# A change to a kernel

A Trainium2 kernel in Tile for eight cores. Each change is traced through the code before it is run; then its result is given, and at the end why.

## The inputs

From the reference program:

~~~python
D_MODEL = 1024
BATCH = 1
SEQ = 256
DEPTH = 2
GRID_W = 64
N_FOURIER_GROUPS = 4
FOURIER_GROUP_DIM = D_MODEL // 8
FOURIER_WIDTH = N_FOURIER_GROUPS * FOURIER_GROUP_DIM
CHUNK = 128
N_GATE_GROUPS = 4
GATE_GROUP_DIM = D_MODEL // 8
GATE_WIDTH = N_GATE_GROUPS * GATE_GROUP_DIM
AB_IN_WIDTH = FOURIER_WIDTH + 2 * GATE_WIDTH
AB_OUT_WIDTH = FOURIER_WIDTH + GATE_WIDTH
HEAD_DIM = 128
N_HEADS = D_MODEL // HEAD_DIM
N_KV_HEADS = 2
KV_GROUP = N_HEADS // N_KV_HEADS
QKV_WIDTH = (N_HEADS + 2 * N_KV_HEADS) * HEAD_DIM
Q_BLOCK = 128
ROPE_THETA = 10000.0
ROPE_FREQS_PER_AXIS = HEAD_DIM // 4
D_FF = ((8 * D_MODEL // 3 + 255) // 256) * 256
EPS = 1e-6
N_EVEN = (DEPTH + 1) // 2
N_ODD = DEPTH // 2
kernel_name = "hybrid_fourier_gmlp_axial_gqa_macaron_encoder"
_drawn_inputs = setup_float32
def setup_float32(seed: int = 0) -> dict:
    key = jax.random.key(0)
    ks = jax.random.split(key, 24)
    f32 = jnp.float32
    def w(k, shape, fan_in):
        return jax.random.normal(k, shape, f32) * (fan_in ** -0.5)
    def gain(k, shape):
        return 1.0 + 0.02 * jax.random.normal(k, shape, f32)
    return {
        "x": jax.random.normal(ks[0], (BATCH, SEQ, D_MODEL), f32),
        "ffn1_norm": gain(ks[1], (DEPTH, D_MODEL)),
        "ffn1_w_gate": w(ks[2], (DEPTH, D_MODEL, D_FF), D_MODEL),
        "ffn1_w_up": w(ks[3], (DEPTH, D_MODEL, D_FF), D_MODEL),
        "ffn1_w_down": w(ks[4], (DEPTH, D_FF, D_MODEL), D_FF),
        "mix_norm": gain(ks[5], (DEPTH, D_MODEL)),
        "ab_w_in": w(ks[6], (N_EVEN, D_MODEL, AB_IN_WIDTH), D_MODEL),
        "ab_v_norm": gain(ks[7], (N_EVEN, N_GATE_GROUPS, GATE_GROUP_DIM)),
        "ab_w_s": w(ks[8], (N_EVEN, N_GATE_GROUPS, CHUNK, CHUNK), CHUNK),
        "ab_b_s": gain(ks[9], (N_EVEN, N_GATE_GROUPS, CHUNK)),
        "ab_w_out": w(ks[10], (N_EVEN, AB_OUT_WIDTH, D_MODEL), AB_OUT_WIDTH),
        "attn_w_qkv": w(ks[11], (N_ODD, D_MODEL, QKV_WIDTH), D_MODEL),
        "attn_q_norm": gain(ks[12], (N_ODD, HEAD_DIM)),
        "attn_k_norm": gain(ks[13], (N_ODD, HEAD_DIM)),
        "attn_w_o": w(ks[14], (N_ODD, N_HEADS * HEAD_DIM, D_MODEL), N_HEADS * HEAD_DIM),
        "ffn2_norm": gain(ks[15], (DEPTH, D_MODEL)),
        "ffn2_w_gate": w(ks[16], (DEPTH, D_MODEL, D_FF), D_MODEL),
        "ffn2_w_up": w(ks[17], (DEPTH, D_MODEL, D_FF), D_MODEL),
        "ffn2_w_down": w(ks[18], (DEPTH, D_FF, D_MODEL), D_FF),
        "final_norm": gain(ks[19], (D_MODEL,)),
    }
def setup_float32(seed=0):
    import zlib
    import numpy as np
    out = dict(_drawn_inputs(seed))
    spreads = {}
    factors = {'ffn1_norm': 4.815,
     'mix_norm': 3.323,
     'ab_v_norm': 7.763,
     'ab_b_s': 7.877,
     'attn_q_norm': 29.54,
     'attn_k_norm': 25.717,
     'ffn2_norm': 6.114,
     'final_norm': 8.028}
    for name, (base, spread) in spreads.items():
        noise = np.random.default_rng([zlib.crc32(name.encode()), seed]).standard_normal(out[name].shape)
        drawn = base * np.exp(spread * noise) if base else spread * noise
        out[name] = __import__('jax').numpy.asarray(drawn.astype(out[name].dtype))
    for name, factor in factors.items():
        out[name] = (out[name] * factor).astype(out[name].dtype)
    return out
def setup_inputs():
    return {k: jnp.asarray(v).astype(jnp.bfloat16) for k, v in setup_float32(0).items()}
~~~

## The kernel

This version passes the check below. Parts that the changes do not touch are left out, as marked.

~~~python
import numpy as np
import ml_dtypes
import concourse.bass as bass
import concourse.tile as tile
from concourse import mybir
ALL = ("core_a", "core_b", "hbm")
BF = mybir.dt.bfloat16
F32 = mybir.dt.float32
I32 = mybir.dt.int32
HF = mybir.dt.float16
ACT = mybir.ActivationFunctionType
ALU = mybir.AluOpType
AX = mybir.AxisListType
ENG = mybir.EngineType
P = 128
D = 1024
KT = 8
HS = 352
NS = 2
T = 256 // NS
TO = T // 8
W = KT * TO
EPS = 1e-6
PS = 1.0 / 64
# ... lines 25 to 27 left out
    for f in ("ffn1", "ffn2"):
        spec[f + "_w_gate"] = (None, None, ALL)
        spec[f + "_w_up"] = (None, None, ALL)
        spec[f + "_w_down"] = (None, ALL, None)
    spec["attn_w_o"] = (None, ALL, None)
    return spec
# ... lines 34 to 43 stand in the diff
    percore = np.zeros((8, P, 128))
    for r in range(8):
        h = r % 2
        percore[r] = np.concatenate([cd[:, h * 64:h * 64 + 64], sd[:, h * 64:h * 64 + 64]], 1)
    s = np.arange(256)
# ... lines 49 to 55 stand in the diff
    epsr[0] = epsr[0].astype(bf)
    epsr[1] = np.float32(EPS) - epsr[0]
    identb = np.concatenate([ident, epsr], 1)
# ... lines 59 to 65 stand in the diff
    small_np, big_np, percore_np, rope_np, ident_np = _tables()
    small_d = nc.inline_tensor(small_np, name="small_tab")
    big_d = nc.inline_tensor(big_np, name="big_tab")
    percore_d = nc.inline_tensor(percore_np, name="percore_tab")
    rope_d = nc.inline_tensor(rope_np, name="rope_tab")
    ident_d = nc.inline_tensor(ident_np, name="ident_tab")
    pid = nc.sync.partition_id()
    grp = pid // 2
    kv = pid // 4
    dma = nc.sync.dma_start
    adma = nc.scalar.dma_start
    with (
        tc.sbuf_pool(name="const", bufs=1) as cp,
        tc.sbuf_pool(name="wts", bufs=1) as wp,
# ... lines 80 to 82 left out
    ):
        rs_send = [[mp.tile([P, D], HF, name=f"rss{i}_{s}") for s in range(NS)] for i in range(2)] * 3
        rs_recv = [[mp.tile([P, D], HF, name=f"rsr{i}_{s}") for s in range(NS)] for i in range(6)]
        ag_send = [[mp.tile([P, W], HF, name=f"ags{i}_{s}") for s in range(NS)] for i in range(2)] * 3
        ag_recv = [mp.tile([P, NS, 8, KT, TO], HF, name=f"agr{i}") for i in range(5)]
        nr_send = [[mp.tile([P, TO], F32, name=f"nrs{i}_{s}") for s in range(NS)] for i in range(2)] * 3
        nr_recv = [mp.tile([P, NS, 8, TO], F32, name=f"nrr{i}") for i in range(5)]
        fin_send = [mp.tile([TO, D], HF, name=f"fs{s}") for s in range(NS)]
        fin_recv = [mp.tile([8 * TO, D], HF, name=f"fr{s}") for s in range(NS)]
        fr_send = [mp.tile([TO, 1], F32, name=f"frs{s}") for s in range(NS)]
# ... lines 93 to 100 stand in the diff
        V.memset(scr[:], 0.0)
# ... lines 102 to 109 stand in the diff
        xo = cp.tile([NS * TO, D], BF, name="xo")
        dma(out=xt[0][:], in_=ins["x"][0, 0:128, :])
        adma(out=identb[:], in_=ident_d[:, :])
        adma(out=rowg[:], in_=ins["ffn1_norm"].rearrange("l (j p) -> (l j) p", p=P))
        def ffn_tiles(name, l):
            g = wp.tile([P, KT, HS], BF, name=f"{name}g{l}")
            u = wp.tile([P, KT, HS], BF, name=f"{name}u{l}")
            d = wp.tile([P, 3, D], BF, name=f"{name}d{l}")
            V.memset(d[0:32, 2, :], 0.0)
            return g, u, d
        def ffn_pieces(tiles, name, l, hd):
            g, u, d = tiles
            out = []
            for t, n in ((g, "_w_gate"), (u, "_w_up")):
                src = ins[name + n][l].rearrange("(k p) m -> p k m", p=P)
                for k in range(0, KT, 2):
                    out.append((t[:, k:k + 2, :], src[:, k:k + 2, :], 0.55))
            ds_ = ins[name + "_w_down"][l]
            for m in range(2):
                for r in range(0, 128, hd):
                    out.append((d[r:r + hd, m, :], ds_[m * 128 + r:m * 128 + r + hd, :], 0.8 * hd / 128))
            out.append((d[32:128, 2, :], ds_[256:352, :], 0.6))
            return out
        f1l0 = ffn_tiles("ffn1", 0)
        for n, (o, i, _) in enumerate(ffn_pieces(f1l0, "ffn1", 0, 128)):
            if n == 8:
                dma(out=xt[1][:], in_=ins["x"][0, 128:256, :])
            dma(out=o, in_=i)
        dma(out=small[:], in_=small_d[:, :])
        for s in range(NS):
            dma(out=xo[s * TO:(s + 1) * TO, :], in_=ins["x"][0, bass.ds(pid * TO + s * T, TO), :])
        dma(out=rowg2[0:16, :], in_=ins["mix_norm"].rearrange("l (j p) -> (l j) p", p=P))
        dma(out=rowg2[16:32, :], in_=ins["ffn2_norm"].rearrange("l (j p) -> (l j) p", p=P))
        dma(out=rowg2[32:40, :], in_=ins["final_norm"].rearrange("(j p) -> j p", p=P))
        wf = wp.tile([P, KT, 128], BF, name="wf")
        wu = wp.tile([P, KT, 128], BF, name="wu")
        wv = wp.tile([P, KT, 128], BF, name="wv")
        wout = wp.tile([P, D], BF, name="wout")
        wsr = wp.tile([P, P], BF, name="wsr")
        wsT = wp.tile([P, P], HF, name="wsT")
        dmat = wp.tile([P, 128], HF, name="dmat")
        brow = wp.tile([1, P], BF, name="brow")
        vgain = wp.tile([P, P], BF, name="vgain")
        win = ins["ab_w_in"][0].rearrange("(k p) m -> p k m", p=P)
        V.memset(wu[:, :, 0:64], 0.0)
        V.memset(vgain[:, 0:64], 1.0)
        for k in (0, 4):
            dma(out=wv[:, k:k + 4, 64:128], in_=win[:, k:k + 4, bass.ds(pid * 64 + 1024, 64)])
            dma(out=wv[:, k:k + 4, 0:64], in_=win[:, k:k + 4, bass.ds(grp * 128 + 1088 - (pid % 2) * 64, 64)])
            dma(out=wu[:, k:k + 4, 64:128], in_=win[:, k:k + 4, bass.ds(pid * 64 + 512, 64)])
        for k in (0, 4):
            dma(out=wf[:, k:k + 4, :], in_=win[:, k:k + 4, bass.ds(grp * 128, 128)])
        dma(out=dmat[:], in_=percore_d[bass.ds(pid, 1), :, :].rearrange("o p q -> (o p) q"))
        dma(out=wsr[:], in_=ins["ab_w_s"][0, bass.ds(grp, 1), :, :].rearrange("o p q -> (o p) q"))
        dma(out=brow[:], in_=ins["ab_b_s"][0, bass.ds(grp, 1), :])
# ... lines 165 to 190 stand in the diff
        def release(us):
            while queue and us > 0:
                o, i, cost = queue.pop(0)
                first = o[0:1]
                while len(first.shape) > 2:
                    first = first[:, 0]
                if cost > 0.1:
                    nc.gpsimd.memset(first[:, 0:1], 0.0)
                dma(out=o, in_=i)
# ... lines 200 to 207 stand in the diff
        nc.vector.memset(ones_f[:], 1.0)
        epsm = identb[:, P:2 * P]
        mm = nc.tensor.matmul
        tr = nc.tensor.transpose
        prm = ps.tile([P, 512], F32, name="prm", tag="prm")
        pr_ = [prm[:, s * 144:s * 144 + W] for s in range(NS)]
        pm_ = [prm[:, s * 144 + W:s * 144 + W + TO] for s in range(NS)]
        def table(f):
            A.activation(scr[:], scr[:], f)
        def rsqrt(*jobs):
            ch = []
            for out, m, n, p in jobs:
                y, e, q = (ap.tile([P, n], F32, name=f"nw{z}{n}")[0:p, :] for z in "yeq")
                ch.append((out, m, y, e, q))
            for out, m, y, e, q in ch:
                V.tensor_scalar(y.bitcast(I32), m.bitcast(I32), -0.5, RS_K, ALU.mult, ALU.add)
            for out, m, y, e, q in ch:
                V.scalar_tensor_tensor(e, y, RS_S, m, ALU.mult, ALU.mult)
            for out, m, y, e, q in ch:
                V.tensor_tensor(e, e, y, ALU.mult)
            for out, m, y, e, q in ch:
                V.scalar_tensor_tensor(q, e, RS_A, e, ALU.add, ALU.mult)
            for out, m, y, e, q in ch:
                V.scalar_tensor_tensor(q, q, RS_B, e, ALU.add, ALU.mult)
            for out, m, y, e, q in ch:
                V.scalar_tensor_tensor(out, q, RS_C, y, ALU.add, ALU.mult)
        ident16 = cp.tile([P, P], HF, name="ident16")
        identf = cp.tile([P, P], F32, name="identf")
        gcol = cp.tile([P, 64], F32, name="gcol")
# ... lines 237 to 243 stand in the diff
        def v3(t):
            return t.rearrange("p (j t) -> p j t", j=KT)
        nsem = NS * 18
        shared = [t[:] for l in rs_recv for t in l] + [t[:] for t in ag_recv + nr_recv + fin_recv + fr_recv]
        with (
            tc.collective(replica_groups=[list(range(8))], shared_outs=shared, sems=nsem) as cc,
            tc.manual_schedule(engines={ENG.PE, ENG.Activation, ENG.DVE, ENG.Pool}),
        ):
# ... lines 252 to 256 left out
            def gather(dst, src, pat="R p f -> S p R f"):
                sem = sems.pop()
                inc = cc.remote_dma_broadcast_einops(dst, src, remote_sem=sem, repeat=pat)
                cc.wait_inc(sem, inc, acquire=[dst])
            def h_of(i, s, k):
                return h0[:, k, s * T:(s + 1) * T] if i is None else ag_recv[i][:, s, :, k, :]
            def r_of(i, s, n):
                r = rr0[:, s * T:(s + 1) * T] if i is None else nr_recv[i][:, s].rearrange("p r t -> p (r t)")
                return r.unsqueeze(1).to_broadcast([P, n, T])
            def proj(i, s, dst, w):
                vw = dst if i is None else dst.rearrange("p (r t) -> p r t", r=8)
                for k in range(KT):
                    mm(vw, lhsT=w(k), rhs=h_of(i, s, k), start=k == 0, stop=k == KT - 1)
            st = {}
            MC = (0, 128, 224)
            REL = {(i, s): (0, 0, 0) for i in range(6) for s in range(NS)}
# ... lines 273 to 275 left out
            REL[2, 0] = (1.1, 1.1, 1.1)
            REL[2, 1] = (1.1, 0.8, 0.8)
            REL[3, 0] = (1.1, 1.0, 1.0)
            REL[3, 1] = (0, 0, 2.0)
            REL[4, 1] = (0, 0, 9.0)
# ... lines 281 to 297 stand in the diff
                junk = ap.tile([P, D], HF, name="junk", bufs=1)
                A.activation(junk[:], xt[c][:], ACT.Square, accum_out=ssq[:])
# ... lines 300 to 309 stand in the diff
                rstd = ap.tile([P, 1], F32, name="rstd0")
                nc.gpsimd.tensor_tensor(rstd[:], ms[:], nhalf[:], ALU.pow)
                dg = ap.tile([P, P], F32, name="dg")
                nc.gpsimd.tensor_scalar(dg[:], identf[:], rstd[:], None, ALU.mult)
                st["dg", c] = dg
            def start_r(c, tag):
                rb = bank(tag, [P])
                mm(rb[:], lhsT=ones_f[:], rhs=st["dg", c][:], start=True, stop=True)
                A.copy(rr0[:, c * 128:(c + 1) * 128], rb[:])
            def ffn_first(w, gidx):
# ... lines 320 to 332 stand in the diff
                r = rr0[:, 0:T]
                tg, sg, s2 = (ap.tile([P, 3, T], F32, name=n) for n in ("tg", "sg", "s2"))
                a = ap.tile([P, 3, T], HF, name="a")
                for m in range(3):
                    V.tensor_tensor(tg[:, m, :], pg[m][:], r, ALU.mult)
                    A.activation(sg[:, m, :], tg[:, m, :], ACT.Silu)
                for m in range(3):
                    V.tensor_tensor(s2[:, m, :], sg[:, m, :], r, ALU.mult)
                start_sq(1)
                start_t(1)
                for m in range(3):
                    V.scalar_tensor_tensor(a[:, m, :], pu[m][:], PS, s2[:, m, :], ALU.mult, ALU.mult)
                st["a", 0] = a
                start_h(1)
                start_n(1)
                gate(1, None, w, "A")
                down(0, 0, w)
                gate(1, None, w, "B")
                start_r(1, "puA")
# ... lines 352 to 355 left out
            def gate(s, hi, w, part):
                lo, n = (0, 2) if part == "A" else (2, 1)
                pg = bank("pg" + part, [n, T])
                for m in range(n):
                    c = MC[lo + m]
                    proj(hi, s, pg[:, m, :], lambda k: w[0][:, k, c:c + 128])
                st["pg", s, part] = pg
            def gate_act(s, hi):
                t = ap.tile([P, 3, T], F32, name="tg")
                sg = ap.tile([P, 3, T], F32, name="sg")
                s2 = ap.tile([P, 3, T], F32, name="s2")
                parts = (("A", 0, 2), ("B", 2, 1))
                for p, lo, n in parts:
                    V.tensor_tensor(t[:, lo:lo + n, :], st["pg", s, p][:], r_of(hi, s, n), ALU.mult)
                    A.activation(sg[:, lo:lo + n, :], t[:, lo:lo + n, :], ACT.Silu)
                for p, lo, n in parts:
                    V.tensor_tensor(s2[:, lo:lo + n, :], sg[:, lo:lo + n, :], r_of(hi, s, n), ALU.mult)
                st["s2", s] = s2
                st["a", s] = ap.tile([P, 3, T], HF, name="a")
            def up(s, hi, w, m):
                if m != 1:
                    st["pu", s, m] = bank("puA" if m == 0 else "puB", [2 - m // 2, T])
                pu = st["pu", s, 0][:, m, :] if m < 2 else st["pu", s, 2][:, 0, :]
                c = MC[m]
                proj(hi, s, pu, lambda k: w[1][:, k, c:c + 128])
            def up_act(s, m, n):
                V.scalar_tensor_tensor(st["a", s][:, m:m + n, :], st["pu", s, m][:], PS, st["s2", s][:, m:m + n, :], ALU.mult, ALU.mult)
# ... lines 383 to 406 left out
            def reduce_x(i, s, scale):
# ... lines 408 to 410 left out
                sq = ap.tile([P, W], BF, name="sq")
# ... lines 412 to 420 left out
            def reduce_r(i, s, part=None, tag=None):
                r = nr_send[i][s]
                if part in (None, 0):
                    sq = st["sq", s]
                    pm = pm_[s] if tag is None else bank(tag, [TO])[:]
                    mm(pm, lhsT=epsm, rhs=ones_b[:, 0:TO], start=True, stop=False)
                    for j in range(KT):
                        mm(pm, lhsT=ones_d[:], rhs=sq[:, j * TO:(j + 1) * TO], start=False, stop=j == KT - 1)
                    if part == 0:
                        return r[:], pm, TO, P
                    rsqrt((r[:], pm, TO, P))
# ... lines 432 to 435 left out
            def ffn_tail(i, s, hi, w, cbs):
                fx, fh, fr = cbs
                up(s, hi, w, 0)
                fx()
                up(s, hi, w, 1)
                up_act(s, 0, 2)
                fh()
                up(s, hi, w, 2)
# ... lines 444 to 447 left out
            def ffn(i, hi, w, gidx, prev):
                def red(s):
                    return lambda: reduce_x(i, s, 0.5), lambda: reduce_h(i, s, gidx), lambda p=None: reduce_r(i, s, p)
                for s in range(NS):
                    gate(s, hi, w, "A")
                    gate(s, hi, w, "B")
                    gate_act(s, hi)
                    ffn_tail(i, s, hi, w, prev if s == 0 else red(0))
                return red(1)
            def both(i, gidx):
                reduce_x(i, 0, 1.0)
                reduce_h(i, 0, gidx)
                warm("puA", 1)
                reduce_r(i, 0, tag="pd1")
                warm("puA", 2)
                reduce_x(i, 1, 1.0)
                reduce_h(i, 1, gidx)
                warm("puA", 2)
                return nop, nop, (lambda: reduce_r(i, 1))
            def rcol(i, s):
                rc = prm[:, 288 + s:289 + s]
                mm(rc, lhsT=nr_recv[i][0:1, s].rearrange("p r t -> p (r t)"), rhs=ones_f[0:1, 0:1], start=True, stop=True)
                rcs = ap.tile([P, 1], F32, name="rcs")
                V.tensor_copy(rcs[:], rc)
                return rcs
# ... lines 473 to 633 stand in the diff
                    p = bank(("pgA", "pgB")[c], [256])
                    mm(p[:], lhsT=qT[:, c * 128:(c + 1) * 128], rhs=kT[:], start=True, stop=True)
                    psc.append(p)
                for c in range(2):
                    rq = rqs[c]
                    mx = ap.tile([P, 1], F32, name="mx")
                    V.tensor_reduce(mx[:], psc[c][:], AX.X, ALU.max)
                    V.scalar_tensor_tensor(mx[:], mx[:], -1.0, rq[:], ALU.mult, ALU.mult)
                    e = ap.tile([P, 256], HF, name="e")
                    es = ap.tile([P, 1], F32, name="es")
# ... lines 644 to 649 stand in the diff
                        tr(pt[:, z * 128:(z + 1) * 128], e_[c][:, z * 128:(z + 1) * 128], ident16[:])
                    pts = ap.tile([P, 256], HF, name="pts")
                    if c == 0:
                        V.tensor_copy(pts[:], pt[:])
                    else:
                        A.copy(pts[:], pt[:])
                    ptss.append(pts)
                for c in range(2):
                    V.reciprocal(es_[c][:], es_[c][:])
                for c in range(2):
                    po = bank(("pgA", "pgB")[c], [128])
# ... lines 661 to 667 stand in the diff
            def late_consts():
                V.tensor_copy(ident16[:], idb)
                gp = bank("pd1", [64], BF)
                tr(gp[:, 0:40], rowg2[:], identb[0:40, 0:40])
                V.tensor_copy(gcol[:, 16:56], gp[:, 0:40])
                xp = bank("pd2", [KT, NS * TO], BF)
                for k in range(KT):
                    tr(xp[:, k, :], xo[:, k * 128:(k + 1) * 128], identb[0:NS * TO, 0:NS * TO])
                for s in range(NS):
                    V.tensor_copy(v3(x[s][:]), xp[:, :, s * TO:(s + 1) * TO])
            def fourier_consts():
                wsp = bank("puA", [P], BF)
# ... lines 680 to 698 stand in the diff
            for s in range(NS):
                if s == 1:
                    fx()
                    fh()
                sq, xg = st["sq", s], st["xg", s]
                py = [bank(t, [512], HF) for t in ("pgA", "pgB")]
                for j in range(KT):
                    c = j % 4 * 128
                    tr(py[j // 4][0:TO, c:c + 128], xg[:, j * TO:(j + 1) * TO], ident16[:])
                pm = bank("puA", [1])
                mm(pm[0:TO, :], lhsT=epsm[:, 0:TO], rhs=ones_b[:, 0:1], start=True, stop=False)
                for j in range(KT):
                    mm(pm[0:TO, :], lhsT=sq[:, j * TO:(j + 1) * TO], rhs=ones_d[:, 0:1], start=False, stop=j == KT - 1)
                V.tensor_copy(fin_send[s][:, 0:512], py[0][0:TO, :])
                A.copy(fin_send[s][:, 512:1024], py[1][0:TO, :])
                gather(fin_recv[s][:], fin_send[s][:], "R p f -> S (R p) f")
                rsqrt((fr_send[s][:], pm[0:TO, :], 1, TO))
                gather(fr_recv[s][:], fr_send[s][:], "R p f -> S (R p) f")
            for s in range(NS):
                rows = outs[0][0, s * T:(s + 1) * T, :]
                V.tensor_scalar(yo[s][:, 0:768], fin_recv[s][:, 0:768], fr_recv[s][:], None, ALU.mult)
                dma(out=rows[:, 0:768], in_=yo[s][:, 0:768])
                A.activation(yo[s][:, 768:1024], fin_recv[s][:, 768:1024], ACT.Copy, scale=fr_recv[s][:])
                adma(out=rows[:, 768:1024], in_=yo[s][:, 768:1024])
~~~

## The check

Each version is built for the chip and then run in the instruction-level simulator with its race detector on. The run must end, and the outputs must be finite and agree with the reference within bounds. A version can fail by a data race, a semaphore race, a deadlock, NaN or inf, wrong values, a read of memory that it has not written, or a refusal by the build. The simulator fills memory that was never written with NaN and refuses most reads of bytes that still belong to an earlier tile. Tile gives a tile its slot at its first write; tiles of one tag take their slots in the order in which the code first writes them, while other ready work may be reordered; a deadlock over slots is found when the kernel is built. The race detector takes semaphore waits and drains, with what follows from them, as order. Queue order serves between TensorE's matmuls and transposes, except in the row-tile case below; on another engine it does not order a compute instruction's write after an earlier compute instruction's read, whatever the distance. It also counts as data races, when nothing orders them, two engines on one PSUM bank and 32-partition quadrant, reads included; two matmuls from different row tiles of one tiling mode into one bank and quadrant; and two Pool instructions in which different Q7 cores both read or both write the same 16 partitions, the cores being counted from each operand's start partition. A wait on an engine's compute instruction covers its earlier compute instructions. Most reads of SBUF or PSUM bytes last written under another tensor's name are refused, padding included.

## Change 1, to the kernel above

~~~diff
--- before.py
+++ after.py
@@ -34,10 +34,6 @@
 def _tables():
     hf, bf = np.float16, ml_dtypes.bfloat16
     ident = np.eye(P)
-    perm = np.zeros((P, P))
-    for i in range(0, P, 2):
-        perm[i + 1, i] = -1.0
-        perm[i, i + 1] = 1.0
     d = np.arange(128)
     ang = 2 * np.pi * np.outer(d, d) / 128
     cd, sd = np.cos(ang) / np.sqrt(128), np.sin(ang) / np.sqrt(128)
@@ -49,7 +45,7 @@
     angs = 2 * np.pi * np.outer(s, s) / 256
     cs, ss = np.cos(angs) / 16, -np.sin(angs) / 16
     sel = np.tile(np.eye(16), (8, 1))
-    small = np.concatenate([perm, sel], 1)
+    small = sel
     big = np.concatenate([cs[:128], cs[128:], ss[:128], ss[128:]], 1)
     epsr = np.zeros((P, P), np.float32)
     epsr[0] = np.float32(EPS)
@@ -59,7 +55,9 @@
     rows, cols = s // 64, s % 64
     inv = 10000.0 ** (-np.arange(32, dtype=np.float32) / 32)
     a = np.concatenate([rows[:, None] * inv[None], cols[:, None] * inv[None]], 1)
-    rope = np.concatenate([np.repeat(np.cos(a), 2, 1).T, np.repeat(np.sin(a), 2, 1).T], 1)
+    cosr = np.repeat(np.cos(a), 2, 1)
+    sinr = np.repeat(np.sin(a), 2, 1) * np.tile([-1.0, 1.0], 64)
+    rope = np.concatenate([cosr[:128], cosr[128:], sinr[:128], sinr[128:]], 1)
     return small.astype(hf), big.astype(hf), percore.astype(hf), rope.astype(np.float32), identb.astype(bf)
 def kernel(tc, ins, outs):
     nc = tc.nc
@@ -93,8 +91,8 @@
         fr_recv = [mp.tile([8 * TO, 1], F32, name=f"frr{s}") for s in range(NS)]
         V = nc.vector
         A = nc.scalar
-        warmw = cp.tile([P, 512], BF, name="warmw")
-        V.memset(warmw[:], 0.0)
+        warmw = cp.tile([P, 256], BF, name="warmw")
+        nc.gpsimd.memset(warmw[:], 0.0)
         nhalf = cp.tile([P, 1], F32, name="nhalf")
         nc.gpsimd.memset(nhalf[:], -0.5)
         scr = cp.tile([1, 1], F32, name="scr")
@@ -102,8 +100,8 @@
         xt = [cp.tile([P, D], BF, name=f"xt{c}") for c in range(2)]
         identb = cp.tile([P, 2 * P], BF, name="identb")
         idb = identb[:, 0:P]
-        small = cp.tile([P, 144], HF, name="small")
-        perm, sel = small[:, 0:128], small[:, 128:144]
+        small = cp.tile([P, 16], HF, name="small")
+        sel = small[:]
         big = cp.tile([P, 1024], HF, name="big")
         rowg = cp.tile([16, P], BF, name="rowg")
         rowg2 = cp.tile([40, P], BF, name="rowg2")
@@ -165,26 +163,24 @@
         dma(out=vgain[:, 64:128], in_=ins["ab_v_norm"][0].rearrange("g (h d) -> (g h) d", h=2)[bass.ds(pid, 1), :].to_broadcast([P, 64]))
         f2l0 = ffn_tiles("ffn2", 0)
         f1l1 = ffn_tiles("ffn1", 1)
-        wq = wp.tile([P, KT, 128], BF, name="wq")
-        wk = wp.tile([P, KT, 128], BF, name="wk")
-        wvv = wp.tile([P, KT, 128], BF, name="wvv")
+        wkqv = wp.tile([P, KT, 384], BF, name="wkqv")
         wo = wp.tile([P, D], BF, name="wo")
-        rope = wp.tile([P, 2, 256], F32, name="rope")
-        qkrow = cp.tile([2, P], BF, name="qkrow")
+        gqk = cp.tile([P, 2, 128], BF, name="gqk")
+        rope = wp.tile([P, 2, NS, 128], F32, name="rope")
         wqkv = ins["attn_w_qkv"][0].rearrange("(k p) m -> p k m", p=P)
         queue = [
             (big[:], big_d[:, :], 0.8),
             (wout[0:64, :], ins["ab_w_out"][0, bass.ds(pid * 64, 64), :], 0.4),
             (wout[64:128, :], ins["ab_w_out"][0, bass.ds(pid * 64 + 512, 64), :], 0.4),
         ]
+        queue.append((rope[:].rearrange("p a s b -> p (a s b)"), rope_d[:, :], 0.8))
+        for z, n in enumerate(("attn_k_norm", "attn_q_norm")):
+            queue.append((gqk[:, z, :], ins[n][:, :].to_broadcast([P, 128]), 0.09))
         queue += ffn_pieces(f2l0, "ffn2", 0, 64)
         queue += ffn_pieces(f1l1, "ffn1", 1, 64)
-        for t, off in ((wk, kv * 128 + 1024), (wq, pid * 128), (wvv, kv * 128 + 1280)):
+        for z, off in enumerate((kv * 128 + 1024, pid * 128, kv * 128 + 1280)):
             for k in range(0, KT, 4):
-                queue.append((t[:, k:k + 4, :], wqkv[:, k:k + 4, bass.ds(off, 128)], 0.73))
-        queue.append((qkrow[0:1, :], ins["attn_k_norm"][:, :], 0.05))
-        queue.append((qkrow[1:2, :], ins["attn_q_norm"][:, :], 0.05))
-        queue.append((rope[:].rearrange("p a b -> p (a b)"), rope_d[:, :], 0.8))
+                queue.append((wkqv[:, k:k + 4, z * 128:z * 128 + 128], wqkv[:, k:k + 4, bass.ds(off, 128)], 0.73))
         queue += [(wo[r:r + 64, :], ins["attn_w_o"][0][r:r + 64, :], 0.4) for r in (0, 64)]
         queue += ffn_pieces(f1l0, "ffn2", 1, 64)
         f2l1 = f1l0
@@ -200,8 +196,6 @@
                 us -= cost
         ones_d = cp.tile([P, P], BF, name="ones_d")
         nc.vector.memset(ones_d[:], 1.0 / D)
-        ones_h = cp.tile([P, P], BF, name="ones_h")
-        nc.vector.memset(ones_h[:], 1.0 / 128)
         ones_b = cp.tile([P, P], BF, name="ones_b")
         nc.vector.memset(ones_b[:], 1.0)
         ones_f = cp.tile([P, P], F32, name="ones_f")
@@ -237,7 +231,8 @@
         h0 = cp.tile([P, KT, 256], HF, name="h0")
         rr0 = cp.tile([P, 256], F32, name="rr0")
         x = [cp.tile([P, W], F32, name=f"x{s}") for s in range(NS)]
-        qkcol = cp.tile([P, 2], F32, name="qkcol")
+        cgs = cp.tile([P, NS, 2, 128], F32, name="cgs")
+        sgs = cp.tile([P, NS, 2, 128], F32, name="sgs")
         def gain(idx):
             return gcol[:, idx * 8:(idx + 1) * 8]
         GI = {"ffn1": 0, "mix": 2, "ffn2": 4, "final": 6}
@@ -281,17 +276,17 @@
             def bank(tag, shape, dt=F32):
                 return ps.tile([P] + shape, dt, name="b_" + tag, tag=tag)
             def warm(tag, n):
-                t = bank(tag, [512])
+                t = bank(tag, [256])
                 for _ in range(n):
                     mm(t[:], lhsT=warmw[:, 0:128], rhs=warmw[:], start=True, stop=True)
             def start_t(c):
-                tp = (bank("pd0", [KT, 128], BF)[:] if c == 0 else prm[:].bitcast(BF).rearrange("p (k t) -> p k t", k=KT))
-                for k in range(KT):
-                    tr(tp[:, k, :], xt[c][:, k * 128:(k + 1) * 128], idb)
+                tp = [bank("pd0", [4, 128], BF)[:], prm[:, 0:256].bitcast(BF).rearrange("p (k t) -> p k t", k=4)]
                 if c == 0:
                     gp = bank("pd2", [64], BF)
                     tr(gp[:, 0:16], rowg[:], identb[0:16, 0:16])
                     V.tensor_copy(gcol[:, 0:16], gp[:, 0:16])
+                for k in range(KT):
+                    tr(tp[k // 4][:, k % 4, :], xt[c][:, k * 128:(k + 1) * 128], idb)
                 st["tp", c] = tp
             def start_sq(c):
                 ssq = ap.tile([P, 1], F32, name="ssq")
@@ -300,10 +295,12 @@
                 st["ssq", c] = ssq
             def start_h(c):
                 cols = slice(c * 128, (c + 1) * 128)
-                V.tensor_tensor(h0[:, 0:4, cols], st["tp", c][:, 0:4, :],
-                                gain(0)[:, 0:4].unsqueeze(2).to_broadcast([P, 4, 128]), ALU.mult)
-                for k in range(4, KT):
-                    A.activation(h0[:, k, cols], st["tp", c][:, k, :], ACT.Copy, scale=gcol[:, k:k + 1])
+                for b in range(2 - (c == 0)):
+                    V.tensor_tensor(h0[:, 4 * b:4 * b + 4, cols], st["tp", c][b],
+                                    gain(0)[:, 4 * b:4 * b + 4].unsqueeze(2).to_broadcast([P, 4, 128]), ALU.mult)
+                if c == 0:
+                    for k in range(4):
+                        A.activation(h0[:, 4 + k, cols], st["tp", c][1][:, k, :], ACT.Copy, scale=gcol[:, 4 + k:5 + k])
             def start_n(c):
                 ms = ap.tile([P, 1], F32, name="ms0")
                 nc.gpsimd.tensor_scalar(ms[:], st["ssq", c][:], 1.0 / D, EPS, ALU.mult, ALU.add)
@@ -320,13 +317,14 @@
                 start_sq(0)
                 V.tensor_copy(identf[:], idb)
                 start_t(0)
+                warm("puA", 6)
                 start_h(0)
                 start_n(0)
                 pg = [bank(t, [T]) for t in ("pgA", "pgB", "pd1")]
                 pu = [bank(t, [T]) for t in ("puA", "puB", "pd2")]
                 for pp, wt in ((pg, w[0]), (pu, w[1])):
                     for k in range(KT):
-                        if wt is w[1] and k == 0:
+                        if wt is w[0] and k == 4:
                             start_r(0, "pd0")
                         for m in range(3):
                             mm(pp[m][:], lhsT=wt[:, k, MC[m]:MC[m] + 128], rhs=h_of(None, 0, k), start=k == 0, stop=k == KT - 1)
@@ -473,161 +471,173 @@
             def fourier(i, hi, gidx, prev):
                 fx, fh, fr = prev
                 zf = cp.tile([P, 256], HF, name="zf")
-                uv = cp.tile([P, 2, 256], HF, name="uv")
+                u = cp.tile([P, 256], HF, name="ufm")
                 G = cp.tile([P, 256], HF, name="G")
-                ysb, vns, pvg = [], [], []
-                def part1(s):
-                    cols = slice(s * T, (s + 1) * T)
-                    pz, pv, pu = bank("pgB", [T]), bank("pgA", [T]), bank("pd2", [T])
-                    for z, (pt, w) in enumerate(((pz, wf), (pv, wv), (pu, wu))):
-                        if z == 2 and s == 1:
-                            part_y(1)
-                        proj(hi, s, pt[:], lambda k: w[:, k, :])
-                        if z == 0:
-                            A.copy(zf[:, cols], pz[:])
-                        else:
-                            t = ap.tile([P, T], F32, name="tuv")
-                            V.tensor_tensor(t[:], pt[:], r_of(hi, s, 1).rearrange("p o t -> p (o t)"), ALU.mult)
-                            A.activation(uv[:, z - 1, cols], t[:], ACT.Gelu_apprx_tanh)
+                ysb, vns = [], []
+                def proj_z(s):
+                    pz = bank("pgB", [T])
+                    proj(hi, s, pz[:], lambda k: wf[:, k, :])
+                    A.copy(zf[:, s * T:(s + 1) * T], pz[:])
+                def proj_v(s):
+                    pv = bank("pgA", [T])
+                    for k in range(KT):
+                        mm(pv[:], lhsT=h_of(hi, s, k), rhs=wv[:, k, :], start=k == 0, stop=k == KT - 1)
+                    st["pv", s] = pv
+                def proj_u(s):
+                    pu = bank("pd2", [T])
+                    proj(hi, s, pu[:], lambda k: wu[:, k, :])
+                    st["pu", s] = pu
+                def act_v(s):
+                    v = ap.tile([P, 128], F32, name="vgel")
+                    A.activation(v[:], st["pv", s][:], ACT.Gelu_apprx_tanh, scale=st["rcs", s][:])
+                    ssv = ap.tile([P, 1], F32, name="ssv")
+                    jv = ap.tile([P, 128], BF, name="jv")
+                    A.activation(jv[:], v[:], ACT.Square, accum_out=ssv[:])
+                    st["v", s] = (v, ssv)
+                def norm_v(s):
+                    v, ssv = st["v", s]
+                    vr = ap.tile([P, 1], F32, name="vr")
+                    nc.gpsimd.tensor_scalar(vr[:], ssv[:], 1.0 / 128, EPS, ALU.mult, ALU.add)
+                    nc.gpsimd.tensor_tensor(vr[:], vr[:], nhalf[:], ALU.pow)
+                    st["vr", s] = vr
+                def part_n(s):
+                    vn = ap.tile([P, 128], HF, name="vn")
+                    V.scalar_tensor_tensor(vn[:], st["v", s][0][:], st["vr", s][:], vgain[:], ALU.mult, ALU.mult)
+                    vns.append(vn)
+                def act_u(s):
+                    t = ap.tile([P, T], F32, name="tuv")
+                    V.tensor_tensor(t[:], st["pu", s][:], r_of(hi, s, 1).rearrange("p o t -> p (o t)"), ALU.mult)
+                    A.activation(u[:, s * T:(s + 1) * T], t[:], ACT.Gelu_apprx_tanh)
                 def part_y(s):
-                    cols = slice(s * T, (s + 1) * T)
-                    rcs = rcol(hi, s)
                     py = bank("pd1", [128])
-                    mm(py[:], lhsT=zf[:, cols], rhs=dmat[:], start=True, stop=True)
+                    mm(py[:], lhsT=zf[:, s * T:(s + 1) * T], rhs=dmat[:], start=True, stop=True)
                     y = ap.tile([P, 128], HF, name="y")
-                    A.activation(y[:], py[:], ACT.Copy, scale=rcs[:])
+                    A.activation(y[:], py[:], ACT.Copy, scale=st["rcs", s][:])
                     ysb.append(y)
-                def part_v(s):
-                    cols = slice(s * T, (s + 1) * T)
-                    vsq = ap.tile([P, 128], BF, name="vsq")
-                    A.activation(vsq[:], uv[:, 0, cols], ACT.Square)
-                    vg = bank("puA", [128], HF)
-                    tr(vg[:], uv[:, 0, cols], ident16[:])
-                    pm = bank("puB", [1])
-                    mm(pm[:], lhsT=epsm, rhs=ones_b[:, 0:1], start=True, stop=False)
-                    mm(pm[:], lhsT=vsq[:], rhs=ones_h[:, 0:1], start=False, stop=True)
-                    vr = ap.tile([P, 1], F32, name="vr")
-                    st["vn", s] = (vg, vr)
-                    return vr[:], pm[:], 1, P
-                def part_n(s):
-                    vg, vr = st["vn", s]
-                    vn = ap.tile([P, 128], HF, name="vn")
-                    V.scalar_tensor_tensor(vn[:], vg[:], vr[:], vgain[:], ALU.mult, ALU.mult)
-                    vns.append(vn)
                 def part3(s):
                     cols = slice(s * T, (s + 1) * T)
-                    psx = bank("pgA", [128])
+                    psx = bank("puB", [128])
                     mm(psx[:], lhsT=ones_b[0:1, :], rhs=brow[:], start=True, stop=False)
                     mm(psx[:], lhsT=vns[s][:], rhs=wsT[:], start=False, stop=True)
-                    V.scalar_tensor_tensor(G[64:128, cols], psx[64:128, :], PS, uv[64:128, 1, cols], ALU.mult, ALU.mult)
-                part1(0)
-                jv = part_v(0)
+                    V.scalar_tensor_tensor(G[64:128, cols], psx[64:128, :], PS, u[64:128, cols], ALU.mult, ALU.mult)
+                proj_z(0)
+                proj_v(0)
+                proj_u(0)
+                st["rcs", 0] = rcol(hi, 0)
+                act_v(0)
+                act_u(0)
+                norm_v(0)
+                warm("puA", 4)
                 fx()
                 fh()
-                warm("pd0", 1)
+                warm("puA", 2)
                 jr = fr(0)
                 part_y(0)
-                rsqrt(jr, jv)
+                rsqrt(jr)
                 fr(1)
                 part_n(0)
-                warm("pd0", 1)
-                part1(1)
-                jv = part_v(1)
+                warm("puA", 4)
                 part3(0)
-                rsqrt(jv)
-                part_n(1)
+                proj_z(1)
+                proj_v(1)
+                proj_u(1)
+                st["rcs", 1] = rcol(hi, 1)
+                part_y(1)
+                act_v(1)
+                act_u(1)
+                norm_v(1)
                 pf = bank("pgB", [256])
                 for c in range(2):
                     mm(pf[0:64, :], lhsT=ysb[c][:, 0:64], rhs=big[:, c * 256:c * 256 + 256], start=c == 0, stop=False)
                     mm(pf[0:64, :], lhsT=ysb[c][:, 64:128], rhs=big[:, 512 + c * 256:768 + c * 256], start=False, stop=c == 1)
                 A.activation(G[0:64, :], pf[0:64, :], ACT.Copy, scale=PS)
+                warm("puA", 2)
                 send(i, 0, [(G[:, 0:T], wout[:])])
+                part_n(1)
+                warm("puA", 2)
                 part3(1)
+                warm("puA", 2)
                 send(i, 1, [(G[:, T:2 * T], wout[:])])
+                warm("puA", 2)
                 prev = both(i, gidx)
                 table(ACT.Silu)
                 return prev
             def attention(i, hi, gidx, prev):
                 fx, fh, fr = prev
-                vT = cp.tile([P, 256], HF, name="vTa")
                 kT = cp.tile([P, 256], HF, name="kT")
                 qT = cp.tile([P, 256], HF, name="qT")
-                vsb, rqs, dgs, kr = [], [], [], []
+                vsb, rqs = [], []
+                sc = 128 ** -0.5
                 def part1(s):
-                    cols = slice(s * T, (s + 1) * T)
-                    pk, pq, pv = bank("pgA", [T]), bank("pgB", [T]), bank("puA", [T])
-                    proj(hi, s, pk[:], lambda k: wk[:, k, :])
-                    proj(hi, s, pq[:], lambda k: wq[:, k, :])
-                    proj(hi, s, pv[:], lambda k: wvv[:, k, :])
-                    sq = ap.tile([P, 2, T], BF, name="sqq")
-                    gq = ap.tile([P, 2, T], HF, name="gq")
-                    for z, p in enumerate((pk, pq)):
-                        A.activation(sq[:, z, :], p[:], ACT.Square)
-                        A.activation(gq[:, z, :], p[:], ACT.Copy, scale=qkcol[:, z:z + 1])
-                    A.copy(vT[:, cols], pv[:])
-                    st["att", s] = (sq, gq)
-                def part2(s):
-                    cols = slice(s * T, (s + 1) * T)
-                    sq, gq = st["att", s]
+                    pp = [bank(t, [128]) for t in ("pgA", "pgB", "puA")]
+                    ss = ap.tile([P, 2], F32, name="ss")
+                    kq = []
+                    for z in range(3):
+                        for k in range(KT):
+                            mm(pp[z][:], lhsT=h_of(hi, s, k), rhs=wkqv[:, k, z * 128:z * 128 + 128], start=k == 0, stop=k == KT - 1)
+                        if z < 2:
+                            f = ap.tile([P, 128], F32, name=f"kq{z}")
+                            A.copy(f[:], pp[z][:])
+                            j = ap.tile([P, 128], BF, name="jkq")
+                            A.activation(j[:], f[:], ACT.Square, accum_out=ss[:, z:z + 1])
+                            kq.append(f)
+                    st["att", s] = (kq, ss, pp[2])
+                def rope_of(s):
+                    for z in range(2):
+                        f = st["att", s][0][z]
+                        t1 = ap.tile([P, 128], F32, name="t1")
+                        t2 = ap.tile([P, 128], F32, name="t2")
+                        o = ap.tile([P, 128], (F32, HF)[z], name=f"ro{z}")
+                        fv, tv, gv = (t.rearrange("p (f two) -> p f two", two=2) for t in (f[:], t2[:], sgs[:, s, z, :]))
+                        V.tensor_tensor(t1[:], f[:], cgs[:, s, z, :], ALU.mult)
+                        for b in range(2):
+                            V.tensor_tensor(tv[:, :, b], fv[:, :, 1 - b], gv[:, :, b], ALU.mult)
+                        V.tensor_tensor(o[:], t1[:], t2[:], ALU.add)
+                        st["ro", s, z] = o
+                def norms(s):
+                    kq, ss, pv = st["att", s]
                     rcs = rcol(hi, s)
                     ee = ap.tile([P, 1], F32, name="ee")
                     V.reciprocal(ee[:], rcs[:])
                     V.scalar_tensor_tensor(ee[:], ee[:], EPS, ee[:], ALU.mult, ALU.mult)
-                    ms = bank("puB", [2])
-                    for z in range(2):
-                        mm(ms[:, z:z + 1], lhsT=sq[:, z, :], rhs=ones_h[:, 0:1], start=True, stop=True)
-                    pp = bank("pd0", [2, T])
-                    mm(pp[:].rearrange("p z t -> p (z t)"), lhsT=perm, rhs=gq[:].rearrange("p z t -> p (z t)"), start=True, stop=True)
-                    cosb = rope[:, 0, cols].unsqueeze(1).to_broadcast([P, 2, T])
-                    t1 = ap.tile([P, 2, T], F32, name="t1")
-                    nc.gpsimd.tensor_tensor(t1[:], gq[:], cosb, ALU.mult)
-                    m2 = ap.tile([P, 2], F32, name="m2")
-                    V.tensor_scalar(m2[:], ms[:], ee[:], None, ALU.add)
-                    rkq = ap.tile([P, 2], F32, name="rkq")
-                    st["rope", s] = (t1, pp, rkq, rcs)
-                    return rkq[:], m2[:], 2, P
-                def part2b(s):
-                    cols = slice(s * T, (s + 1) * T)
-                    sinb = rope[:, 1, cols].unsqueeze(1).to_broadcast([P, 2, T])
-                    t1, pp, rkq, rcs = st["rope", s]
-                    dg = ap.tile([P, P], F32, name="dgk")
-                    V.tensor_scalar(dg[:], identf[:], rkq[:, 0:1], None, ALU.mult)
-                    t2 = ap.tile([P, 2, T], F32, name="t2")
-                    V.tensor_tensor(t2[:], pp[:], sinb, ALU.mult)
-                    V.tensor_tensor(t1[:, 0, :], t1[:, 0, :], t2[:, 0, :], ALU.add)
-                    rq = ap.tile([P, 1], F32, name="rq")
-                    V.tensor_scalar(rq[:], rkq[:, 1:2], sc, None, ALU.mult)
-                    rqs.append(rq)
-                    st["rope", s] = (t1, t2, dg, rcs)
-                def part3(s):
-                    cols = slice(s * T, (s + 1) * T)
-                    t1, t2, dg, rcs = st["rope", s]
-                    rb = bank("pd1", [P])
-                    mm(rb[:], lhsT=ones_f[:], rhs=dg[:], start=True, stop=True)
-                    V.tensor_tensor(kT[:, cols], t1[:, 0, :], rb[:], ALU.mult)
-                    V.tensor_tensor(qT[:, cols], t1[:, 1, :], t2[:, 1, :], ALU.add)
-                    pv = bank("pd2", [128], HF)
-                    tr(pv[:], vT[:, cols], ident16[:])
                     v = ap.tile([P, 128], HF, name="v")
                     A.activation(v[:], pv[:], ACT.Copy, scale=rcs[:])
                     vsb.append(v)
-                sc = 128 ** -0.5
+                    rk = ap.tile([P, 2], F32, name="rkq")
+                    nc.gpsimd.tensor_scalar(rk[:], ss[:], 1.0 / 128, ee[:], ALU.mult, ALU.add)
+                    nc.gpsimd.tensor_tensor(rk[:], rk[:], nhalf[:, 0:1].to_broadcast([P, 2]), ALU.pow)
+                    rq = ap.tile([P, 1], F32, name="rq")
+                    nc.gpsimd.tensor_scalar(rq[:], rk[:, 1:2], sc, None, ALU.mult)
+                    rqs.append(rq)
+                    st["rk", s] = rk
+                def turn(s):
+                    cols = slice(s * T, (s + 1) * T)
+                    pq = bank("pd1", [128], HF)
+                    tr(pq[:], st["ro", s, 1][:], ident16[:])
+                    V.tensor_copy(qT[:, cols], pq[:])
+                    k16 = ap.tile([P, 128], HF, name="k16")
+                    A.activation(k16[:], st["ro", s, 0][:], ACT.Copy, scale=st["rk", s][:, 0:1])
+                    pk = bank("pd2", [128], HF)
+                    tr(pk[:], k16[:], ident16[:])
+                    V.tensor_copy(kT[:, cols], pk[:])
                 part1(0)
+                rope_of(0)
+                warm("pd0", 2)
                 fx()
                 fh()
-                jk = part2(0)
+                norms(0)
+                warm("pd0", 2)
                 jr = fr(0)
-                rsqrt(jr, jk)
+                rsqrt(jr)
                 fr(1)
-                part2b(0)
-                warm("pd1", 2)
+                turn(0)
+                warm("pd0", 6)
                 part1(1)
-                jk = part2(1)
-                part3(0)
-                rsqrt(jk)
-                part2b(1)
+                rope_of(1)
+                norms(1)
+                warm("pd0", 6)
+                turn(1)
                 release(7.0)
-                part3(1)
                 oT = cp.tile([P, 256], HF, name="oT")
                 psc, es_, e_, ptss = [], [], [], []
                 for c in range(2):
@@ -644,6 +654,7 @@
                     A.activation(e[:], psc[c][:], ACT.Exp, bias=mx[:], scale=rq[:], accum_out=es[:])
                     e_.append(e)
                     es_.append(es)
+                warm("pd0", 8)
                 for c in range(2):
                     pt = bank(("puA", "puB")[c], [256], HF)
                     for z in range(2):
@@ -661,7 +672,9 @@
                     for z in range(2):
                         mm(po[:], lhsT=vsb[z][:], rhs=ptss[c][:, z * 128:(z + 1) * 128], start=z == 0, stop=z == 1)
                     V.tensor_scalar(oT[:, c * 128:(c + 1) * 128], po[:], PS, None, ALU.mult)
+                for c in range(2):
                     send(i, c, [(oT[:, c * T:(c + 1) * T], wo[:])], scale=es_[c][:])
+                warm("puA", 4)
                 prev = both(i, gidx)
                 table(ACT.Silu)
                 return prev
@@ -680,19 +693,23 @@
                 tr(wsp[:], wsr[:], idb)
                 V.tensor_copy(wsT[:], wsp[:])
             def attn_consts():
-                qp = bank("puA", [2], BF)
-                tr(qp[:], qkrow[:], identb[0:2, 0:2])
-                V.tensor_copy(qkcol[:], qp[:])
+                for z in range(2):
+                    g = gqk[:, z, :].unsqueeze(1).to_broadcast([P, NS, 128])
+                    gv = gqk[:, z, :].rearrange("p (f two) -> p f two", two=2)
+                    nc.gpsimd.tensor_tensor(cgs[:, :, z, :], rope[:, 0], g, ALU.mult)
+                    for b in range(2):
+                        o, i = (t.rearrange("p s (f two) -> p s f two", two=2)[:, :, :, b] for t in (sgs[:, :, z, :], rope[:, 1]))
+                        nc.gpsimd.tensor_tensor(o, i, gv[:, :, 1 - b].unsqueeze(1).to_broadcast([P, NS, 64]), ALU.mult)
             table(ACT.Silu)
-            warm("puA", 6)
+            warm("puA", 14)
             prev = ffn_first(f1l0, GI["mix"])
             table(ACT.Gelu_apprx_tanh)
             fourier_consts()
             prev = fourier(1, 0, GI["ffn2"], prev)
             prev = ffn(2, 1, f2l0, GI["ffn1"] + 1, prev)
+            attn_consts()
             prev = ffn(3, 2, f1l1, GI["mix"] + 1, prev)
             table(ACT.Exp)
-            attn_consts()
             prev = attention(4, 3, GI["ffn2"] + 1, prev)
             fx, fh, fr = ffn(5, 4, f2l1, GI["final"], prev)
             yo = [cp.tile([P, D], BF, name=f"yo{s}") for s in range(NS)]
~~~

### Trace

1. Hunks in order.
 - `_tables`: drops `perm`, `small` becomes `sel`, and `rope` becomes token-major with signed sines, [128, 512].
 - Constants: `warmw` is [P, 256] and set on Pool; `small` is [P, 16].
 - Weights and queue: `wkqv`, `gqk` and a 4-D `rope`; rope and gains move ahead of `ffn2` layer 0.
 - `ones_h` and `qkcol` leave; `cgs` and `sgs` arrive.
 - `warm`, `start_t` and `start_h`: transposes are split over banks pd0 and prm.
 - `ffn_first`: six warm matmuls are added and `start_r(0)` moves earlier.
 - `fourier`: v is projected token-major, its norm goes to Pool, and psx moves to puB.
 - `attention`: k, q and v are token-major, rope is on DVE, norms are on Pool.
 - Softmax gets more warm matmuls, and both sends follow both `oT` halves.
 - `attn_consts` runs on Pool before `ffn(3)`.

2. Rope table. `a` is [256, 64], so `np.repeat(..., 2, 1)` gives [256, 128]. The four blocks are cos chunks 0 and 1, then sin chunks 0 and 1, which is the order of `rope[P, 2, NS, 128]`. Partition p of chunk s is token 128s+p. `h_of` yields (r t), token s*128 + r*16 + t, the same order.

3. Is the rotation sign right? The old matmul gave output[i] = -g[i+1] and output[i+1] = g[i]. Now `t2[even] = f[odd] * sgs[even]`, with `sgs[even] = -sin * gain[odd]` from `gv[:, :, 1 - b]`. For b=1, `t2[odd] = f[even] * sin * gain[even]`. `t1` carries cos times its own gain. Both equal the old formula. z=0 is k in `gqk`, in `wkqv` and in the offset list (kv*128+1024), and z=1 is q.

4. Startup transposes. `tp[0]` is [4, 128] bf16, 1024 bytes in pd0. `tp[1]` is `prm[:, 0:256].bitcast(BF)`, also 512 bf16. k=0..3 go to `tp[0]`, k=4..7 to `tp[1]` at k%4. For c=0, `range(1)` lets DVE read pd0, and ACT reads prm for rows 4..7 with `gcol[:, 4 + k:5 + k]`. For c=1, `range(2)` makes DVE cover both. The engines are on different banks for c=0. The c=1 transposes rewrite prm after ACT's reads, which is a tracked write after read on one tile.

5. Does `start_r(0, "pd0")` at w[0], k=4 make a cycle? rb takes pd0 after DVE's `start_h(0)`. DVE needs `gcol`, from gp, transposed before the eight. rb's operand dg needs Pool, which needs ssq, ACT's first work here, and identf, copied before. ACT's `A.copy(rr0...)` follows its four activations. Nothing earlier waits on rb. The open groups lie in pgA, pgB and pd1, so its start flag clears only pd0. The added `warm("puA", 6)` finishes before pu takes puA.

6. Queue and first reads. `attn_consts` reads rope and gqk. All three DMAs sit before every `ffn2` layer 0 piece, which `ffn(2)` reads, so they are issued before. The moved items add 0.98 ahead of f2l0 (end 8.2 to 9.18) and of f1l1 (14.8 to 15.78); the last wkqv piece ends at 20.16, where rope formerly ended at 20.08. The early release amounts and the body of `send` are left out. Could a weight piece therefore be late? `while queue and us > 0` can overshoot on a call, but the printed lines cannot settle this fully; it remains a doubt.

7. `attn_consts` shapes. `rope[:, 0]` is [P, 2, 128] and `g` is broadcast to the same. With b chosen, out and in are [P, 2, 64], and gain is [P, 64] unsqueezed and broadcast. All operands are SBUF, so Pool may touch them, and all start at partition 0, so core k takes the same partitions in each. The two halves of `sgs` together fill every column.

8. Fourier v. `lhsT=h_of(hi, s, k)` is [P, 8, 16] in (r t) order, rhs `wv[:, k, :]` is [P, 128], and pv is token by channel in pgA. The stationary operand has steps 128 and 1 within a partition and keeps its partition in dim 0; the Trainium skill states no rule against it beyond a constant column step for the fast load. Whether the builder accepts three dims is not shown. Gelu takes scale rcs per token, matching the old product with r. The mean over 128 channels and EPS go through two Pool ops, in place and on the same cores. `vn` then has the layout part3 wants.

9. Fourier banks and live tiles. pgB: pz(0) read, pz(1) read, then pf. pgA: pv(0) is read by `act_v(0)` before `proj_v(1)`. pd2: pu(0) is read by `act_u(0)` first. pd1: py(0) is read before py(1). puB holds psx, read by DVE. Each slot's readers stand earlier in the code than its next writer. `y` has two live copies. The old code likewise kept two of `y`, `rq` and `e`; the pool depth is left out.

10. Does `rcol` disturb prm? Its start flag clears bits over the bank. It is placed before `fx()` in fourier and between `fh()` and `fr(0)` in attention; `fr` opens and closes its own group in one call. Bits are cleared, data stay, so finished sums survive. `rcol(hi, 1)` comes after `fr(1)` in both functions.

11. Attention. The accumulator outputs write `ss[:, 0]` and `ss[:, 1]`. `rk = (ss/128 + ee)^-0.5` with ee = EPS/rcs² equals the old normalisation. The q rotation stays unnormalised in fp16 as gq did, with values around some hundreds to a few thousand, inside fp16. k16 is normalised before rounding. Each `tr` writes fp16 from fp16 with `ident16`. pp[2] in puA is read by `norms(0)` before `part1(1)` takes puA. The kT and qT halves are complete before the scores. rq still carries q's scale into the softmax.

12. Sends moved after both `oT` halves: pgA and pgB are read by DVE first, and `es_` keeps two live tiles as before. The added warms use pd0 and puA with no unread owner left in the printed code.

13. Pool order. Norm work in fourier and attention now shares Pool with release memsets. Those memsets wait for readers earlier in the code, and `attn_consts` waits only for DMAs already issued, so no backward wait appears. `warmw` is written on Pool, and PE's first warm matmul has a tracked dependency on it. Its 256 columns match bank [256].

14. Space: cgs and sgs add 4096 bytes and gqk 512, offset by warmw, small, ones_h, uv and vT; working tiles roughly balance. Growth is a few KiB and the total cannot be formed.

15. Weighing. No certain fault was found. The riskiest new access is Pool's read of `rope` and `gqk` in `attn_consts`, closed by their place in `queue` before the pieces that `ffn(2)` must already have read. Remaining doubts are the unseen release amounts and the three-dim stationary operand. The forecast is a pass.

Verdict before the run: it passes the check (chance of passing: 75 in 100).

### Result

The version was refused by the build.

~~~text
AssertionError: matmul: the stationary operand (lhsT) lowers to [[2048, 128], [128, 8], [1, 16]], which must be a [K, M] pattern with exactly one free dimension (got 3 dims including the partition dim); slice or rearrange lhsT so its free dims merge (the compiler back end: "RHS AP can only have one free dimension")
~~~

## Trying a fix

The build refuses a stationary operand `[[2048, 128], [128, 8], [1, 16]]`. It is `lhsT=h_of(hi, s, k)`, which the change put in `proj_v`: in `ag_recv`, [P, NS, 8, KT, TO], a partition holds 2·8·8·16 = 2048 elements, the 8 sender blocks lie KT·TO = 128 apart, and 16 tokens run together, so two free dims cannot merge. Step 8 left this only as a doubt. `part1` of `attention` has the same slip. A repair can supply 128 tokens per k with step 1 and keep the token-major products. The gather's caller is left out, and slices of 16 tokens would miss the 32-partition output tiles. So DVE copies each block in (r t) order into `h0`, idle after `ffn_first`, before each stationary use.

~~~diff
--- before.py
+++ after.py
@@ -259,4 +259,7 @@
                 r = rr0[:, s * T:(s + 1) * T] if i is None else nr_recv[i][:, s].rearrange("p r t -> p (r t)")
                 return r.unsqueeze(1).to_broadcast([P, n, T])
+            def flat(i, s):
+                for k in range(KT):
+                    V.tensor_copy(h_of(None, s, k).rearrange("p (r t) -> p r t", r=8), h_of(i, s, k))
             def proj(i, s, dst, w):
                 vw = dst if i is None else dst.rearrange("p (r t) -> p r t", r=8)
@@ -480,7 +483,8 @@
                     A.copy(zf[:, s * T:(s + 1) * T], pz[:])
                 def proj_v(s):
+                    flat(hi, s)
                     pv = bank("pgA", [T])
                     for k in range(KT):
-                        mm(pv[:], lhsT=h_of(hi, s, k), rhs=wv[:, k, :], start=k == 0, stop=k == KT - 1)
+                        mm(pv[:], lhsT=h_of(None, s, k), rhs=wv[:, k, :], start=k == 0, stop=k == KT - 1)
                     st["pv", s] = pv
                 def proj_u(s):
@@ -573,7 +577,8 @@
                     ss = ap.tile([P, 2], F32, name="ss")
                     kq = []
+                    flat(hi, s)
                     for z in range(3):
                         for k in range(KT):
-                            mm(pp[z][:], lhsT=h_of(hi, s, k), rhs=wkqv[:, k, z * 128:z * 128 + 128], start=k == 0, stop=k == KT - 1)
+                            mm(pp[z][:], lhsT=h_of(None, s, k), rhs=wkqv[:, k, z * 128:z * 128 + 128], start=k == 0, stop=k == KT - 1)
                         if z < 2:
                             f = ap.tile([P, 128], F32, name=f"kq{z}")
~~~

Each stationary operand becomes `h0[:, k, s * T:(s + 1) * T]`, one free dim of 128 with step 1, in unchanged token order. `h0` adds no space, and its rewrites wait for tracked PE reads. The copies wait on gathers announced earlier in the code, so no cycle should arise. The first refusal may have hidden another: a space total, a late weight piece, or a hazard in the new Pool work. These leave moderate doubt. Chance of passing: 72 in 100.

The patched version passed the check.

The pass confirms that copying each slice into `h0` gives stationary operands that the build accepts and values that agree; the patched version was not run on a chip. The patch cures the fault at both places, though no run tested either alone. PE now also waits for eight DVE copies per chunk, and attention's copies wait for fourier's reads of `h0`. That `h0` is idle, and the early gathers, rest partly on left-out lines.

## Why change 1 failed

The rule that decides comes from the message: a matmul's stationary operand has exactly one free dimension. In the passing kernel the slices of `ag_recv` were always moving operands, since `proj` puts `w(k)` in `lhsT` and `h_of(i, s, k)` in `rhs`. The message names no call; `fourier` is called before `attention`, so the first such matmul in the code is the one in `proj_v(0)`.

On a chip. The build refuses this version, so no program exists and nothing reaches a chip.

The trace in hindsight. Step 8 stood at the fault: it read `lhsT=h_of(hi, s, k)`, wrote "[P, 8, 16]", and then said "Whether the builder accepts three dims is not shown". Step 15 kept this as a mere doubt and forecast a pass. It also gave "steps 128 and 1" without testing whether the two dimensions merge.

The printed code gave warning. Every other printed `lhsT` is a single run or one that merges, such as `nr_recv[i][0:1, s].rearrange("p r t -> p (r t)")`, whose dimensions are contiguous. The Trainium skill's page "TensorE: Matmul & The Clock Gate" likewise speaks of one column step for the weights, though only as a condition for the fast load.

Step 11 checked attention's arithmetic but never its `lhsT=h_of(hi, s, k)`. Step 15 ranked the Pool read of `rope` and `gqk` as the riskiest access, above this operand swap, and the patched version passed with that read unchanged. The queue sums in step 6 and the byte counts in step 14 recount correctly.

To carry over. When a change gives a matmul a new `lhsT`, write it out as steps and counts and check that its free dimensions merge into one; a slice that served as `rhs` with two free dimensions that do not merge is refused as the stationary operand.
